# Retention layer: gate/value pair projection with one more Winograd chunk, and its final block sums moved from the Vector engine to accumulating DMAs

A Trainium2 kernel in Tile, reviewed for correctness before it was run.

## The reference

~~~python
import jax
import jax.numpy as jnp
from jax import lax
import numpy as np
D_MODEL = 2048
BATCH = 1
SEQ = 256
DEPTH = 2
N_A_LAYERS = DEPTH // 2
N_B_LAYERS = DEPTH - N_A_LAYERS
RMS_EPS = 1e-6
ROPE_BASE = 10000.0
RET_HEADS = 8
RET_QK_DIM = D_MODEL // RET_HEADS
RET_V_DIM = 2 * D_MODEL // RET_HEADS
RET_CHUNK = 128
MLA_HEADS = D_MODEL // 128
MLA_NOPE_DIM = 128
MLA_ROPE_DIM = 64
MLA_V_DIM = 128
MLA_KV_RANK = 512
MLA_Q_RANK = 3 * MLA_KV_RANK
ATTN_BLOCK = 128
D_FF = 4 * D_MODEL
kernel_name = "yoco_retention_mla_hybrid"
def rms_norm(x, gain):
    xf = x.astype(jnp.float32)
    y = xf * lax.rsqrt(jnp.mean(xf * xf, axis=-1, keepdims=True) + RMS_EPS)
    return (y * gain.astype(jnp.float32)).astype(x.dtype)
def rope_tables(positions, dim):
    inv_freq = 1.0 / (ROPE_BASE ** (jnp.arange(0, dim, 2, dtype=jnp.float32) / dim))
    ang = positions.astype(jnp.float32)[..., None] * inv_freq
    return jnp.cos(ang), jnp.sin(ang)
def apply_rope(x, cos, sin):
    half = x.shape[-1] // 2
    xf = x.astype(jnp.float32)
    x1, x2 = xf[..., :half], xf[..., half:]
    return jnp.concatenate([x1 * cos - x2 * sin, x2 * cos + x1 * sin], axis=-1).astype(x.dtype)
def retention(h, w_in, w_out, cos, sin):
    b, s, _ = h.shape
    H, dk, dv, C = RET_HEADS, RET_QK_DIM, RET_V_DIM, RET_CHUNK
    n_chunks = s // C
    proj = h @ w_in
    q, k, v, gate = jnp.split(proj, [H * dk, 2 * H * dk, 2 * H * dk + H * dv], axis=-1)
    q = apply_rope(q.reshape(b, s, H, dk), cos[:, :, None], sin[:, :, None]).astype(jnp.float32)
    k = apply_rope(k.reshape(b, s, H, dk), cos[:, :, None], sin[:, :, None]).astype(jnp.float32) * (dk ** -0.5)
    v = v.reshape(b, s, H, dv).astype(jnp.float32)
    def to_chunks(t):
        return t.reshape(b, n_chunks, C, H, t.shape[-1]).transpose(0, 3, 1, 2, 4)
    q, k, v = to_chunks(q), to_chunks(k), to_chunks(v)
    log_gamma = jnp.log1p(-jnp.exp2(-5.0 - jnp.arange(H, dtype=jnp.float32)))
    n = jnp.arange(C, dtype=jnp.float32)
    diff = n[:, None] - n[None, :]
    decay = jnp.where(diff >= 0, jnp.exp(jnp.maximum(diff, 0.0) * log_gamma[:, None, None]), 0.0)
    scores = jnp.einsum('bhcnd,bhcmd->bhcnm', q, k) * decay[None, :, None]
    o_intra = jnp.einsum('bhcnm,bhcme->bhcne', scores, v)
    xi = jnp.exp((n + 1.0)[None, :] * log_gamma[:, None])
    zeta = jnp.exp((C - 1.0 - n)[None, :] * log_gamma[:, None])
    chunk_decay = jnp.exp(C * log_gamma)[None, :, None, None]
    qs = (q * xi[None, :, None, :, None]).transpose(2, 0, 1, 3, 4)
    ks = (k * zeta[None, :, None, :, None]).transpose(2, 0, 1, 3, 4)
    vs = v.transpose(2, 0, 1, 3, 4)
    def step(state, inp):
        qc, kc, vc = inp
        out = jnp.einsum('bhnd,bhde->bhne', qc, state)
        state = chunk_decay * state + jnp.einsum('bhmd,bhme->bhde', kc, vc)
        return state, out
    state0 = jnp.zeros((b, H, dk, dv), jnp.float32)
    _, o_cross = lax.scan(step, state0, (qs, ks, vs))
    o = o_intra + o_cross.transpose(1, 2, 0, 3, 4)
    o = o.transpose(0, 2, 3, 1, 4).reshape(b, s, H, dv)
    o = o * lax.rsqrt(jnp.mean(o * o, axis=-1, keepdims=True) + RMS_EPS)
    o = o.reshape(b, s, H * dv).astype(h.dtype)
    return (jax.nn.silu(gate) * o) @ w_out
def mla_shared_kv(h, w_kv_down, kv_norm, w_kv_up, k_nope_norm, k_pe_norm, cos, sin):
    b, s, _ = h.shape
    down = h @ w_kv_down
    c_kv = rms_norm(down[..., :MLA_KV_RANK], kv_norm)
    k_pe = down[..., MLA_KV_RANK:]
    kv = (c_kv @ w_kv_up).reshape(b, s, MLA_HEADS, MLA_NOPE_DIM + MLA_V_DIM)
    k_nope = rms_norm(kv[..., :MLA_NOPE_DIM], k_nope_norm)
    v = kv[..., MLA_NOPE_DIM:]
    k_pe = apply_rope(rms_norm(k_pe, k_pe_norm), cos, sin)
    return k_nope, k_pe, v
def mla_attention(h, w_dq, q_norm, w_uq, q_nope_norm, q_pe_norm, w_o, k_nope, k_pe, v, cos, sin):
    b, s, _ = h.shape
    H = MLA_HEADS
    n_blocks = s // ATTN_BLOCK
    c_q = rms_norm(h @ w_dq, q_norm)
    q = (c_q @ w_uq).reshape(b, s, H, MLA_NOPE_DIM + MLA_ROPE_DIM)
    q_nope = rms_norm(q[..., :MLA_NOPE_DIM], q_nope_norm)
    q_pe = apply_rope(rms_norm(q[..., MLA_NOPE_DIM:], q_pe_norm), cos[:, :, None], sin[:, :, None])
    scale = (MLA_NOPE_DIM + MLA_ROPE_DIM) ** -0.5
    qn_b = q_nope.reshape(b, n_blocks, ATTN_BLOCK, H, MLA_NOPE_DIM).transpose(1, 0, 3, 2, 4)
    qp_b = q_pe.reshape(b, n_blocks, ATTN_BLOCK, H, MLA_ROPE_DIM).transpose(1, 0, 3, 2, 4)
    kpos = jnp.arange(s)
    def attend(args):
        i, qn, qp = args
        sc = jnp.einsum('bhqd,bkhd->bhqk', qn, k_nope) + jnp.einsum('bhqr,bkr->bhqk', qp, k_pe)
        sc = sc.astype(jnp.float32) * scale
        qpos = i * ATTN_BLOCK + jnp.arange(ATTN_BLOCK)
        sc = jnp.where(kpos[None, :] <= qpos[:, None], sc, -jnp.inf)
        p = jax.nn.softmax(sc, axis=-1).astype(v.dtype)
        return jnp.einsum('bhqk,bkhd->bqhd', p, v)
    o = lax.map(attend, (jnp.arange(n_blocks), qn_b, qp_b))
    o = o.transpose(1, 0, 2, 3, 4).reshape(b, s, H * MLA_V_DIM)
    return o @ w_o
def sq_relu_mlp(h, w1, w2):
    return jnp.square(jax.nn.relu(h @ w1)) @ w2
def setup_inputs(seed: int = 0) -> dict:
    key = jax.random.key(seed)
    ks = jax.random.split(key, 24)
    f32 = jnp.float32
    out_gain = (2.0 * DEPTH) ** -0.5
    def w(k, shape, fan_in, gain=1.0):
        return jax.random.normal(k, shape, f32) * (gain * fan_in ** -0.5)
    def g(k, shape):
        return 1.0 + 0.02 * jax.random.normal(k, shape, f32)
    nA, nB = N_A_LAYERS, N_B_LAYERS
    ret_in_width = 2 * RET_HEADS * RET_QK_DIM + 2 * RET_HEADS * RET_V_DIM
    x = jax.random.normal(ks[0], (BATCH, SEQ, D_MODEL), f32)
    offset = jax.random.randint(ks[1], (BATCH, 1), 0, 1024, dtype=jnp.int32)
    positions = offset + jnp.arange(SEQ, dtype=jnp.int32)[None, :]
    return {
        "x": x,
        "positions": positions,
        "norm_mix": g(ks[2], (DEPTH, D_MODEL)),
        "norm_mlp": g(ks[3], (DEPTH, D_MODEL)),
        "ret_w_in": w(ks[4], (nA, D_MODEL, ret_in_width), D_MODEL),
        "ret_w_out": w(ks[5], (nA, RET_HEADS * RET_V_DIM, D_MODEL), RET_HEADS * RET_V_DIM, out_gain),
        "kv_norm_in": g(ks[6], (D_MODEL,)),
        "mla_w_kv_down": w(ks[7], (D_MODEL, MLA_KV_RANK + MLA_ROPE_DIM), D_MODEL),
        "mla_kv_norm": g(ks[8], (MLA_KV_RANK,)),
        "mla_w_kv_up": w(ks[9], (MLA_KV_RANK, MLA_HEADS * (MLA_NOPE_DIM + MLA_V_DIM)), MLA_KV_RANK),
        "mla_k_nope_norm": g(ks[10], (MLA_NOPE_DIM,)),
        "mla_k_pe_norm": g(ks[11], (MLA_ROPE_DIM,)),
        "mla_w_dq": w(ks[12], (nB, D_MODEL, MLA_Q_RANK), D_MODEL),
        "mla_q_norm": g(ks[13], (nB, MLA_Q_RANK)),
        "mla_w_uq": w(ks[14], (nB, MLA_Q_RANK, MLA_HEADS * (MLA_NOPE_DIM + MLA_ROPE_DIM)), MLA_Q_RANK),
        "mla_q_nope_norm": g(ks[15], (nB, MLA_NOPE_DIM)),
        "mla_q_pe_norm": g(ks[16], (nB, MLA_ROPE_DIM)),
        "mla_w_o": w(ks[17], (nB, MLA_HEADS * MLA_V_DIM, D_MODEL), MLA_HEADS * MLA_V_DIM, out_gain),
        "mlp_w1": w(ks[18], (DEPTH, D_MODEL, D_FF), D_MODEL),
        "mlp_w2": w(ks[19], (DEPTH, D_FF, D_MODEL), D_FF, out_gain),
    }
def reference(x, positions, norm_mix, norm_mlp, ret_w_in, ret_w_out, kv_norm_in,
              mla_w_kv_down, mla_kv_norm, mla_w_kv_up, mla_k_nope_norm, mla_k_pe_norm,
              mla_w_dq, mla_q_norm, mla_w_uq, mla_q_nope_norm, mla_q_pe_norm, mla_w_o,
              mlp_w1, mlp_w2):
    ret_cos, ret_sin = rope_tables(positions, RET_QK_DIM)
    mla_cos, mla_sin = rope_tables(positions, MLA_ROPE_DIM)
    k_nope = k_pe = v = None
    for layer in range(DEPTH):
        if layer < N_A_LAYERS:
            h = rms_norm(x, norm_mix[layer])
            x = x + retention(h, ret_w_in[layer], ret_w_out[layer], ret_cos, ret_sin)
        else:
            j = layer - N_A_LAYERS
            if j == 0:
                k_nope, k_pe, v = mla_shared_kv(rms_norm(x, kv_norm_in), mla_w_kv_down, mla_kv_norm,
                                                mla_w_kv_up, mla_k_nope_norm, mla_k_pe_norm,
                                                mla_cos, mla_sin)
            h = rms_norm(x, norm_mix[layer])
            x = x + mla_attention(h, mla_w_dq[j], mla_q_norm[j], mla_w_uq[j], mla_q_nope_norm[j],
                                  mla_q_pe_norm[j], mla_w_o[j], k_nope, k_pe, v, mla_cos, mla_sin)
        x = x + sq_relu_mlp(rms_norm(x, norm_mlp[layer]), mlp_w1[layer], mlp_w2[layer])
    return x
_drawn_inputs = setup_inputs
def setup_inputs(seed=0):
    import zlib
    import numpy as np
    out = dict(_drawn_inputs(seed))
    spreads = {}
    factors = {'norm_mix': 4.4,
     'norm_mlp': 3.551,
     'kv_norm_in': 8.0,
     'mla_kv_norm': 8.0,
     'mla_k_nope_norm': 8.0,
     'mla_k_pe_norm': 8.0,
     'mla_q_norm': 8.0,
     'mla_q_nope_norm': 8.0,
     'mla_q_pe_norm': 8.0}
    for name, (base, spread) in spreads.items():
        noise = np.random.default_rng([zlib.crc32(name.encode()), seed]).standard_normal(out[name].shape)
        drawn = base * np.exp(spread * noise) if base else spread * noise
        out[name] = jnp.asarray(drawn.astype(out[name].dtype))
    for name, factor in factors.items():
        out[name] = (out[name] * factor).astype(out[name].dtype)
    return out
~~~

## The kernel before

This version passed the check below.

Parts that the change does not touch are left out, as marked.

~~~python
import itertools
import math
from contextlib import ExitStack
import numpy as np
import concourse.bass as bass
import concourse.tile as tile
from concourse import mybir
from concourse._compat import with_exitstack
F32 = mybir.dt.float32
F32R = mybir.dt.float32r
BF16 = mybir.dt.bfloat16
I32 = mybir.dt.int32
AF = mybir.ActivationFunctionType
ALU = mybir.AluOpType
AX = mybir.AxisListType
PSUM = bass.MemoryType.PSUM
class Firsts:
    def __init__(self, pairs):
        self.pairs = pairs
    def __len__(self):
        return len(self.pairs)
    def __getitem__(self, i):
        return self.pairs[i][0]
P = 128
NT = 2
S = NT * P
D = 2048
KD = D // P
NB = 4
EPS = 1e-6
RH, RDK, RDV = 8, 256, 512
NOPE, ROPE, MV, KVR, QR = 128, 64, 128, 512, 1536
KV_NBS, Q_NB = (320, 256), 384
GROUPS = (4, 4, 4, 4)
SEVEN = (3, 5, 7)
QUERY, FOUR = (3, 4, 6, 7), (3, 5, 6, 7)
PI = math.pi
G_MIX0, G_MLP0, G_KV, G_MIX1, G_MLP1 = 0, 16, 32, 48, 64
G_CKV, G_CQ, G_KN, G_QN, G_ALL = 80, 84, 96, 97, 98
C_INVR, C_INVM, C_MASK, C_ID, C_ALL = 0, 128, 160, 544, 672
MAGIC = 1.5 * 2.0**23
MAGIC_HI = 1.5 * 2.0**35
# ... lines 43 to 48 left out
def yoco(ctx: ExitStack, tc: tile.TileContext, a):
    nc = tc.nc
    pool = ctx.enter_context(tc.tile_pool(name="sb", bufs=1))
    psum = ctx.enter_context(tc.tile_pool(name="ps", bufs=1, space=PSUM))
    def f2k(shape, name, dtype=F32):
        return pool.tile([P, *shape], dtype, tag="f2k", bufs=14, name=name)
    def small(w, name):
        return pool.tile([P, w], F32, tag="small", bufs=36, name=name)
# ... lines 57 to 59 left out
    def bank(tag, shape, name):
        t = psum.tile([P, 512], F32, tag=tag, bufs=4 if tag == "acc" else 2, name=name)
        return shaped(t, shape)
    def two_banks(name):
        return psum.tile([P, 2, 512], F32, tag="at", bufs=1, name=name)
    def act_tile(name, dtype=F32R):
        return pool.tile([P, 2, 2, S], dtype, tag="act", bufs=24, name=name)
    queue = []
    clock, count = [0], itertools.count()
    def later(n, fn):
        queue.append((clock[0] + n, next(count), fn))
    def run_first():
# ... lines 72 to 74 left out
    def tick():
        clock[0] += 1
        while queue and min(q[0] for q in queue) <= clock[0]:
            run_first()
    def need(items, n):
        while len(items) < n:
            run_first()
    gains = pool.tile([P, G_ALL], F32, name="gains")
    cst = pool.tile([P, C_ALL], F32, name="cst")
    pos_i = pool.tile([P, NT], I32, name="pos_i")
    gpe = pool.tile([P, 2 * ROPE], F32, name="gpe")
# ... lines 86 to 88 left out
    neg_half = pool.tile([P, 16], F32, name="neg_half")
    nc.gpsimd.memset(neg_half, -0.5)
    warm = small(1, "warm")
    nc.scalar.copy(warm, neg_half[:, 0:1])
    dram = ctx.enter_context(tc.tile_pool(name="dr", bufs=1, space=bass.MemoryType.DRAM))
    x_home = [[dram.tile([P, 512], F32, name=f"xh_{t}_{b}") for b in range(NB)] for t in range(NT)]
    x = [[None] * NB for t in range(NT)]
    def x_tiles(name):
        def bring(b):
            both = act_tile(f"x_{name}{b}", F32)
            for t in range(NT):
                x[t][b] = both[:, t].rearrange("p i s -> p (i s)")
                nc.gpsimd.dma_start(x[t][b], x_home[t][b])
        for b in range(NB):
            later(2 * b, lambda b=b: bring(b))
    def to_home(c, p):
        for j in range(2):
            for t in range(NT):
                for part in c[t][j]:
                    nc.gpsimd.dma_start(x_home[t][2 * p + j], part, accum_op=ALU.add)
    def into_x(done, c, p):
        for j in range(2):
            later(2 * j, lambda j=j: done(2 * p + j, [c[t][j] for t in range(NT)]))
    def gain(col):
        return gains[:, col : col + 1]
    def rstd(total, n, w, name):
        m = small(w, f"{name}_m")
        nc.gpsimd.tensor_scalar(m, total, 1.0 / n, EPS, op0=ALU.mult, op1=ALU.add)
        r = small(w, f"{name}_r")
        nc.gpsimd.tensor_tensor(r, m, neg_half[:, :w], op=ALU.pow)
        return r
    def rstds(total, sizes, name):
# ... lines 121 to 123 left out
        for i, n in enumerate(sizes):
            nc.vector.tensor_scalar(view[:, :, i], total[:, :, i], 1.0 / n, EPS, op0=ALU.mult, op1=ALU.add)
        nc.gpsimd.tensor_tensor(r, m, neg_half[:, :w], op=ALU.pow)
        return r.rearrange("p (t i h) -> p t i h", t=NT, i=len(sizes))
    def square_sum(src, acc, name):
        junk = pool.tile([P, 512], BF16, tag="junk", bufs=1, name=f"{name}_sq")
        nc.scalar.activation(junk[:, : src.free_size()], src, AF.Square, accum_out=acc)
    def split(h, l, src, scale=None):
        if scale is None:
            nc.scalar.copy(h, src)
            nc.vector.tensor_tensor(l, src, h.bitcast(F32), op=ALU.subtract)
        else:
            nc.scalar.activation(h, src, AF.Copy, scale=scale)
            nc.vector.scalar_tensor_tensor(
                l, src, scale, h.bitcast(F32), op0=ALU.mult, op1=ALU.subtract
            )
    def split_act(v, src, scales=(None, None)):
# ... lines 141 to 151 left out
    def stream(w, chunk, cols, name, use, done=None, before=None):
        raw = pool.tile([P, 2048], F32, tag="raw", bufs=3, name=f"{name}_raw")
# ... lines 154 to 156 left out
        for half in range(2):
            wh = pool.tile([P, 1024], F32R, tag="wh", bufs=5, name=f"{name}_wh{half}")
            wl = pool.tile([P, 1024], F32R, tag="wl", bufs=5, name=f"{name}_wl{half}")
# ... lines 160 to 213 left out
    def quad(w, chunk, x, mm, name):
        raw = pool.tile([P, 2048], F32, tag="raw", bufs=3, name=f"{name}_raw")
# ... lines 216 to 221 left out
        def parts(src, n, part):
            wh = pool.tile([P, 1024], F32R, tag="wh", bufs=5, name=f"{name}_wh{part}")
            wl = pool.tile([P, 1024], F32R, tag="wl", bufs=5, name=f"{name}_wl{part}")
# ... lines 225 to 239 left out
        u = [pool.tile([P, 2, 512], F32, tag="us", bufs=2, name=f"{name}_u{i}") for i in range(2)]
        nc.vector.tensor_tensor(
            u[0], raw[:, 0:1024].rearrange("p (i n) -> p i n", i=2),
            raw[:, 1024:1536].unsqueeze(1).to_broadcast([P, 2, 512]), op=ALU.add,
        )
        nc.vector.tensor_tensor(u[1][:, 0], u[0][:, 0], raw[:, 512:1024], op=ALU.add)
        nc.vector.tensor_tensor(u[1][:, 1], u[1][:, 0], raw[:, 1536:], op=ALU.add)
        mm("p1", a(0, 0), b11)
        mm("c12", s(3), b22)
# ... lines 249 to 255 left out
        mm("p7", s(0), u3)
    def gemm_pair(w, chunk0, act, kinds, name, done):
        made = {}
        total, count = {}, {}
# ... lines 260 to 286 left out
    def pair_out(c, name, done):
# ... lines 288 to 291 left out
        v, u = (f2k([512], f"{name}_{i}") for i in "vu")
        nc.vector.tensor_tensor(v, c["p6"], o["p1"], op=ALU.add)
        nc.vector.tensor_tensor(u, c["p7"], v, op=ALU.add)
        def rest():
            nc.vector.tensor_tensor(v, o["p5"], v, op=ALU.subtract)
            nc.vector.tensor_tensor(o["p5"], o["p5"], u, op=ALU.subtract)
            done([[(o["c11"], o["p1"]), (o["c12"], v)], [(o["c21"], u), (o["c22"], o["p5"])]])
        later(1, rest)
    def summed(c):
        for row in c:
            for block in row:
                nc.vector.tensor_tensor(block[0], block[0], block[1], op=ALU.add)
        return [[block[0] for block in row] for row in c]
    def with_sums(blocks, name):
# ... lines 306 to 308 left out
        nc.vector.tensor_tensor(sums[:, 2], sums[:, 1], blocks[:, 0], op=ALU.subtract)
        nc.vector.tensor_tensor(sums[:, 3], blocks[:, 2], sums[:, 2], op=ALU.add)
        more = act_tile(f"{name}_more")
        split_act(more, sums.rearrange("p (j t) n -> p j (t n)", j=2))
# ... lines 313 to 324 left out
    def gemm_blocks(w, chunk_of, w_pair, act, nk, name, done):
# ... lines 326 to 332 left out
        for b in range(2):
            need(act, 2 * n)
            last_piece(w, chunk_of(b), first[b], parts, nk, 512, f"{name}{b}", lambda acc, b=b: done(b, acc))
        gemm_pair(w_pair, 0, act, [k in FOUR for k in range(8)], f"{name}p", lambda c: into_x(done, c, 1))
    def x_block_t(blocks, b, g0s, outs, name, sums):
        for k2 in range(2):
            tp = transposed(
                lambda t, j: blocks[t][:, (2 * k2 + j) * P : (2 * k2 + j + 1) * P], f"{name}_tp{b}{k2}"
            )
            for g0, out in zip(g0s, outs):
                scales = [gain(g0 + b * 4 + k2 * 2 + j) for j in range(2)]
                v = act_tile(f"{name}{g0}_{b}{k2}")
                if not sums or g0 == G_KV:
                    split_act(v, tp, scales)
                    out.append(v)
                elif 2 * b + k2 in sums:
                    u = f2k([2, S], f"{name}u_{b}{k2}")
                    for j in range(2):
                        nc.scalar.activation(u[:, j], tp[:, j], AF.Copy, scale=scales[j])
                    split_act(v, u)
                    out.append((v, with_sums(u, f"{name}{b}{k2}")))
                else:
                    split_act(v, tp, scales)
                    out.append((v, None))
    def x_rstd(ss, name):
        r = []
        for t in range(NT):
            tot = small(1, f"{name}_tot{t}")
            nc.vector.reduce_sum(tot, ss[t], axis=AX.X)
            r.append(rstd(tot, D, 1, f"{name}{t}"))
        return r
    def add_to_x(acc, b, ss, name):
        for t in range(NT):
            for part in acc[t] if isinstance(acc[t], tuple) else (acc[t],):
                nc.vector.tensor_tensor(x[t][b], part, x[t][b], op=ALU.add)
            if ss is not None:
                square_sum(x[t][b], ss[t][:, b : b + 1], f"{name}_{t}{b}")
    def into_next(ss, g0s, outs, r, name, sums=()):
        def done(b, acc):
            add_to_x(acc, b, ss, name)
            blocks = [x[t][b] for t in range(NT)]
            for t in range(NT):
                nc.gpsimd.dma_start(x_home[t][b], blocks[t])
            later(1, lambda: x_block_t(blocks, b, g0s, outs, name, sums))
            if b == NB - 1:
                r.extend(x_rstd(ss, name))
        return done
    c1, c2, c3 = _pi_parts()
    pos_f = pool.tile([P, NT], F32, name="pos_f")
    def sincos(inv, w, name):
        n = NT * w
        def f2k(shape, name):
            return shaped(act_tile(name, F32).rearrange("p j i s -> p (j i s)"), shape)
        ang = f2k([NT, w], f"{name}_ang")
        for t in range(NT):
            nc.gpsimd.tensor_scalar(ang[:, t], inv, pos_f[:, t : t + 1], None, op0=ALU.mult)
        flat = ang.rearrange("p t w -> p (t w)")
        k = f2k([2, n], f"{name}_k")
        for i in range(2):
            nc.gpsimd.tensor_scalar(k[:, i], flat, 1 / (2 * PI), 0.25 * i, op0=ALU.mult, op1=ALU.add)
        nc.gpsimd.tensor_scalar(k, k, MAGIC, -MAGIC, op0=ALU.add, op1=ALU.add)
        kh = f2k([2, n], f"{name}_kh")
        nc.gpsimd.tensor_scalar(kh, k, MAGIC_HI, -MAGIC_HI, op0=ALU.add, op1=ALU.add)
        kl = f2k([2, n], f"{name}_kl")
        nc.gpsimd.tensor_tensor(kl, k, kh, op=ALU.subtract)
        r = f2k([2, n], f"{name}_rr")
        both = flat.unsqueeze(1).to_broadcast([P, 2, n])
        part = f2k([2, n], f"{name}_part")
        def less(dst, src, kk, c):
            nc.gpsimd.tensor_scalar(part, kk, c, None, op0=ALU.mult)
            nc.gpsimd.tensor_tensor(dst, src, part, op=ALU.subtract)
        less(r, both, kh, c1)
        for kk, c in ((kl, c1), (kh, c2), (kl, c2), (k, c3)):
            less(r, r, kk, c)
        nc.gpsimd.tensor_scalar(r[:, 1], r[:, 1], PI / 2, None, op0=ALU.add)
        nc.gpsimd.tensor_scalar(k, r, 1 / (2 * PI), MAGIC, op0=ALU.mult, op1=ALU.add)
        nc.gpsimd.tensor_scalar(k, k, -MAGIC, None, op0=ALU.add)
        for c in (c1, c2 + c3):
            less(r, r, k, c)
        lim = 3.1415925
        nc.gpsimd.tensor_scalar(r, r, lim, -lim, op0=ALU.min, op1=ALU.max)
        def finish(zero):
            sc = f2k([2, n], f"{name}_sc")
            nc.scalar.activation(sc, r, AF.Sin, bias=zero)
            return sc.rearrange("p i (t w) -> p i t w", t=NT)
        return finish
    scale = (NOPE + ROPE) ** -0.5
    rope_tab = pool.tile([P, 2, S], F32, name="rope_tab")
    pe_tabs = [[pool.tile([P, 2, ROPE], F32, name=f"petab{t}{i}") for i in range(2)] for t in range(NT)]
    gqn = pool.tile([P, 1], F32, name="gqn")
    def mla_tables():
        sm = mla_sc[0](no_turn[0])
        for t in range(NT):
            for i, s in ((0, 1.0), (1, scale)):
                tab = pe_tabs[t][i]
                g = gpe[:, i * ROPE : (i + 1) * ROPE]
                for half in range(2):
                    cols = slice(half * 32, half * 32 + 32)
                    other = slice(32 - half * 32, 64 - half * 32)
                    nc.vector.scalar_tensor_tensor(
                        tab[:, 0, cols], sm[:, 1, t], s, g[:, cols], op0=ALU.mult, op1=ALU.mult
                    )
                    nc.vector.scalar_tensor_tensor(
                        tab[:, 1, cols], sm[:, 0, t], s * (2 * half - 1), g[:, other], op0=ALU.mult, op1=ALU.mult
                    )
    def ret_tables():
        nc.vector.tensor_copy(pos_f, pos_i)
        ret_sc.append(sincos(cst[:, C_INVR : C_INVR + 128], 128, "tr"))
    def scale_tables():
        r0.extend(x_rstd(ss0, "n0"))
        zero = small(1, "no_turn")
        nc.gpsimd.tensor_scalar(zero, r0[1], 0.0, None, op0=ALU.mult)
        no_turn.append(zero)
        sc = ret_sc[0](zero)
        scaled = f2k([2, NT, P], "tr_scaled")
        for t in range(NT):
            nc.vector.tensor_scalar(scaled[:, :, t], sc[:, :, t], r0[t], None, op0=ALU.mult)
        def turn():
            nc.scalar.copy(rope_tab, transposed(lambda t, j: scaled[:, j, t], "tr_tp"))
        later(2, turn)
    act0, sums0, r0, ret_sc, mla_sc, no_turn = [], [], [], [], [], []
    def first_inputs(c):
        t = f2k([2, S], f"x0t_{c}")
        nc.sync.dma_start(t, a["xt"][:, 2 * c : 2 * c + 2, :])
        v = act_tile(f"a0_{c}")
        split_act(v, t, [gain(G_MIX0 + 2 * c + j) for j in range(2)])
        act0.append(v)
        sums0.append(None)
        if c in SEVEN:
            def sum_up():
                for j in range(2):
                    nc.scalar.activation(t[:, j], t[:, j], AF.Copy, scale=gain(G_MIX0 + 2 * c + j))
                sums0[c] = with_sums(t, f"a0s_{c}")
            later(9 + c, sum_up)
    ss0 = [small(NB, f"ss0_{t}") for t in range(NT)]
    def x_in(t, b):
        return a["x"][t * P : (t + 1) * P, b * 512 : (b + 1) * 512]
    def load_x(b):
        for t in range(NT):
            x0 = f2k([512], f"x0_{t}{b}")
            nc.sync.dma_start(x0, x_in(t, b))
            square_sum(x0, ss0[t][:, b : b + 1], f"n0_{t}{b}")
            nc.gpsimd.dma_start(x_home[t][b], x0)
    def start(half):
        first_inputs(half)
        if half == 3:
            nc.sync.dma_start(pos_i, a["pos"])
            nc.sync.dma_start(cst, a["cst"])
            nc.sync.dma_start(gpe, a["gpe"])
        if half == 5:
            ret_tables()
        if half == 7:
            for b in range(NB):
                later(2 + b, lambda b=b: load_x(b))
            later(6, scale_tables)
            later(12, lambda: mla_sc.append(sincos(cst[:, C_INVM : C_INVM + 32], 32, "tm")))
            later(20, mla_tables)
    def ret_rope(acc, out, name, wait):
        u = f2k([2, S], f"{name}_u")
        for i in range(2):
            nc.scalar.copy(u[:, i], acc[i][:, S:])
            nc.vector.tensor_tensor(u[:, i], acc[i][:, 0:S], u[:, i], op=ALU.add)
        def rotate():
            q = f2k([2, S], f"{name}_q")
            v = f2k([2, S], f"{name}_v")
            cos = rope_tab[:, 1].unsqueeze(1).to_broadcast([P, 2, S])
            nc.vector.tensor_tensor(q, u, cos, op=ALU.mult)
            for i in range(2):
                nc.vector.tensor_tensor(v[:, i], u[:, 1 - i], rope_tab[:, 0], op=ALU.mult)
            nc.vector.tensor_tensor(q[:, 0], q[:, 0], v[:, 0], op=ALU.subtract)
            nc.vector.tensor_tensor(q[:, 1], q[:, 1], v[:, 1], op=ALU.add)
            out.append(q)
        later(wait, rotate)
    def ret_scores(h, qk, out):
        dec = f2k([S], f"dec{h}")
        nc.sync.dma_start(dec, a["decay"][h])
        def go():
            q, k = qk
            sc = bank("tp", [3 * P], f"sc{h}")
            for m in range(NT):
                dst = sc[:, m * S : m * S + S - m * P]
                for j in range(2):
                    nc.tensor.matmul(dst, k[:, j, m * P : (m + 1) * P], q[:, j, m * P : S], start=j == 0, stop=j == 1)
            st = f2k([3 * P], f"st{h}")
            nc.vector.tensor_tensor(st[:, 0:S], sc[:, 0:S], dec, op=ALU.mult)
            nc.vector.tensor_tensor(st[:, S:], sc[:, S:], dec[:, 0:P], op=ALU.mult)
            sh = f2k([3 * P], f"sh{h}", F32R)
            sl = f2k([3 * P], f"sl{h}", F32R)
            split(sh, sl, st)
            out.extend((sh, sl))
        return go
    def ret_out(h, s, v, gate, y_act):
        o = two_banks(f"o{h}")
        ys = []
        for t in range(NT):
            for m in range(t + 1):
                lo = m * S + (t - m) * P
                sh, sl = (i[:, lo : lo + P] for i in s)
                vh, vl = v[m]
                nc.tensor.matmul(o[:, t], sh, vh, start=m == 0, stop=False)
                nc.tensor.matmul(o[:, t], sh, vl, start=False, stop=False)
                nc.tensor.matmul(o[:, t], sl, vh, start=False, stop=m == t)
        for t in range(NT):
            so = small(1, f"so{h}{t}")
            square_sum(o[:, t], so, f"o{h}{t}")
            ro = rstd(so, RDV, 1, f"o{h}{t}")
            y = f2k([512], f"y{h}{t}")
            nc.vector.scalar_tensor_tensor(y, o[:, t], ro, gate[t], op0=ALU.mult, op1=ALU.mult)
            ys.append(y)
        def turn():
            for k2 in range(2):
                tp = transposed(lambda t, j: ys[t][:, (2 * k2 + j) * P : (2 * k2 + j + 1) * P], f"ytp{h}{k2}")
                yt = act_tile(f"y{h}{k2}")
                more = None
                if len(y_act) in (SEVEN if h < RH // 2 else SEVEN[1:]):
                    u = f2k([2, S], f"yu{h}{k2}")
                    nc.scalar.copy(u, tp)
                    split_act(yt, u)
                    more = with_sums(u, f"y{h}{k2}")
                else:
                    split_act(yt, tp)
                y_act.append((yt, more))
        later(2, turn)
    ss = [small(NB, f"ss1_{t}") for t in range(NT)]
    act, r = [], []
    into_n1 = into_next(ss, [G_MLP0], [act], r, "n1", SEVEN)
    halves = [[], []]
    def ret_projected(h, qk, gate, v, s):
        wait = 0 if h else 8
        def keyed(acc):
            ret_rope(acc, qk, f"rk{h}", max(wait - 4, 0))
            later(max(wait - 4, 0) + (2 if h else 1), ret_scores(h, qk, s))
        gemm_t(a["ret_w_qk"], h * 2, act0, KD, f"rq{h}", lambda acc: ret_rope(acc, qk, f"rq{h}", max(wait - 2, 0)))
        gemm_t(a["ret_w_qk"], (RH + h) * 2, act0, KD, f"rk{h}", keyed)
    def ret_valued(src, h, s, v, gate):
        for t in range(NT):
            vh = f2k([512], f"vh{h}{t}", F32R)
            vl = f2k([512], f"vl{h}{t}", F32R)
            split(vh, vl, src[t], r0[t])
            v.append((vh, vl))
        later(1, lambda: ret_out(h, s, v, gate, halves[h // 4]))
    def ret_out_half(i):
        w = a["ret_w_out"]
        if i:
            x_tiles("ro")
        for p in range(2):
            first = SEVEN[1:] if i else SEVEN
            def done(c, p=p):
                into_x(into_n1, c, p) if i else to_home(c, p)
            gemm_pair(w, p * 16 + 8 * i, halves[i], [k in first for k in range(8)], f"ro{i}{p}", done)
    for h in range(RH):
        qk, gate, v, s = [], [], [], []
        if h == 0:
            def gated(acc, gate=gate):
                src = [f2k([512], f"gate_raw{t}") for t in range(NT)]
                for t in range(NT):
                    nc.scalar.copy(src[t], acc[t])
                def silu():
                    for t in range(NT):
                        g = f2k([512], f"gate0{t}")
                        nc.scalar.activation(g, src[t], AF.Silu, scale=r0[t])
                        gate.append(g)
                later(8, silu)
            gemm(a["ret_w_gv0"], 0, act0, KD, 512, "rg0", gated, start)
            ret_projected(h, qk, gate, v, s)
            gemm(
                a["ret_w_gv0"], 4, act0, KD, 512, "rv0",
                lambda acc, v=v, s=s, gate=gate: ret_valued(acc, 0, s, v, gate),
            )
            continue
        def paired(c, h=h, gate=gate, v=v, s=s):
            c = summed(c)
            for t in range(NT):
                nc.scalar.activation(c[t][0], c[t][0], AF.Silu, scale=r0[t])
                gate.append(c[t][0])
            ret_valued([c[t][1] for t in range(NT)], h, s, v, gate)
        ret_projected(h, qk, gate, v, s)
        if h == RH // 2:
            ret_out_half(0)
        need(r0, NT)
        while None in [sums0[k] for k in SEVEN]:
            run_first()
        gemm_pair(a["ret_w_gv"], (h - 1) * 8, list(zip(act0, sums0)), [k in SEVEN for k in range(8)], f"rp{h}", paired)
    ret_out_half(1)
    def mlp(layer, act, r, done):
        w1, w2 = a[f"mlp_w1_{layer}"], a[f"mlp_w2_{layer}"]
        f0 = 0
        for gi, nf in enumerate(GROUPS):
            hid, blocks = [], []
            kinds = [i in SEVEN for i in range(2 * nf)]
            last = gi == len(GROUPS) - 1
            def up(c, p, hid=hid, blocks=blocks):
                need(r, NT)
                c = summed(c)
                for t in range(NT):
                    for i in range(2):
                        nc.scalar.activation(c[t][i], c[t][i], AF.Relu, scale=r[t])
                def turn(i):
                    for q in (2 * i, 2 * i + 1):
                        name = f"hid{layer}_{p}{q}"
                        tp = transposed(
                            lambda t, j: c[t][q // 2][:, (q % 2 * 2 + j) * P : (q % 2 * 2 + j + 1) * P], f"{name}_tp"
                        )
                        u = f2k([2, S], f"{name}_u")
                        nc.scalar.activation(u, tp, AF.Square)
                        v = act_tile(name)
                        split_act(v, u)
                        blocks.append((v, with_sums(u, name) if len(blocks) in SEVEN else None))
                        hid.append(v)
                later(0, lambda: turn(0))
                later(1, lambda: turn(1))
            for p in range(f0 // 2, (f0 + nf) // 2):
                seven = SEVEN if p else SEVEN[1:]
                gemm_pair(
                    w1, p * 8, act, [i in seven for i in range(8)], f"u{layer}_{p}", lambda c, p=p, up=up: up(c, p)
                )
            if last:
                x_tiles(f"mlp{layer}")
            for p in range(2):
                if last and p:
                    for b in (2, 3):
                        need(hid, 2 * nf)
                        gemm(
                            a[f"mlp_w2t_{layer}"], (b - 2) * nf, hid, 4 * nf, 512, f"d{layer}_{gi}{b}",
                            lambda acc, b=b: done(b, acc),
                        )
                    continue
                def add(c, p=p, last=last):
                    into_x(done, c, p) if last else to_home(c, p)
                gemm_pair(w2, p * 32 + 2 * f0, blocks, kinds, f"d{layer}_{gi}{p}", add)
            f0 += nf
    ss = [small(NB, f"ss2_{t}") for t in range(NT)]
    act_kv, act_q, r2 = [], [], []
    mlp(0, act, r, into_next(ss, [G_KV, G_MIX1], [act_kv, act_q], r2, "n2", QUERY))
    need(r2, 2)
    def pe_rope(dst, u, src, t, i, heads):
        def tab(j, lo, n):
            return pe_tabs[t][i][:, j, lo : lo + n].unsqueeze(1).to_broadcast([P, heads, n])
        nc.vector.tensor_tensor(dst, src, tab(0, 0, 64), op=ALU.mult)
        nc.vector.tensor_tensor(u[:, :, 0:32], src[:, :, 32:64], tab(1, 0, 32), op=ALU.mult)
        nc.vector.tensor_tensor(u[:, :, 32:64], src[:, :, 0:32], tab(1, 32, 32), op=ALU.mult)
        nc.vector.tensor_tensor(dst, dst, u, op=ALU.add)
    down = [[], []]
    sck = [small(2, f"sck{t}") for t in range(NT)]
    rc, ckv = [], []
    kpe_t = pool.tile([P, 2, S], F32R, name="kpe_t")
    def downed(acc, b):
        for t in range(NT):
            d = f2k([KV_NBS[b]], f"down{t}{b}")
            nc.scalar.activation(d, acc[t], AF.Copy, scale=r2[t])
            down[t].append(d)
            square_sum(d[:, 0:S], sck[t][:, b : b + 1], f"ck{t}{b}")
        if b == 0:
            return
        kps = []
        for t in range(NT):
            tot = small(1, f"cktot{t}")
            nc.vector.reduce_sum(tot, sck[t], axis=AX.X)
            rc.append(rstd(tot, KVR, 1, f"ck{t}"))
            spe = small(1, f"spe{t}")
            raw = down[t][0][:, S:]
            square_sum(raw, spe, f"kpe{t}")
            rp = rstd(spe, ROPE, 1, f"kpe{t}")
            kp = f2k([2, 2, ROPE], f"kp{t}")
            nc.vector.tensor_scalar(kp[:, 1, 1], raw, rp, None, op0=ALU.mult)
            pe_rope(kp[:, 0, 0:1], kp[:, 1, 0:1], kp[:, 1, 1:2], t, 0, 1)
            parts = f2k([2, 2, ROPE], f"kpp{t}", F32R)
            for i in range(2):
                nc.scalar.copy(parts[:, 0, i], kp[:, 0, 0])
            nc.vector.tensor_tensor(parts[:, 1, 0], kp[:, 0, 0], parts[:, 0, 0].bitcast(F32), op=ALU.subtract)
            nc.vector.memset(parts[:, 1, 1].bitcast(F32), 0.0)
            kps.append(parts.bitcast(F32))
        def turn():
            tp = transposed(lambda t, j: kps[t][:, j].rearrange("p h c -> p (h c)"), "kpe_tp")
            nc.scalar.copy(kpe_t, tp)
            for k2 in range(2):
                tp = transposed(lambda t, j: down[t][k2][:, j * P : (j + 1) * P], f"ckvtp{k2}")
                v = act_tile(f"ckv{k2}")
                split_act(v, tp, [gain(G_CKV + 2 * k2 + j) for j in range(2)])
                ckv.append(v)
        later(2, turn)
    for b in range(2):
        gemm(a[f"mla_w_kv_down_{b}"], 0, act_kv, KD, KV_NBS[b], f"kd{b}", lambda acc, b=b: downed(acc, b))
    ssq = [small(3, f"ssq{t}") for t in range(NT)]
    cq, rq = [], []
    def queried(acc, b):
        cqb = []
        for t in range(NT):
            c = f2k([512], f"cq{b}{t}")
            nc.scalar.activation(c, acc[t], AF.Copy, scale=r2[t])
            square_sum(c, ssq[t][:, b : b + 1], f"cq{b}{t}")
            cqb.append(c)
            if b == 2:
                tot = small(1, f"cqtot{t}")
                nc.vector.reduce_sum(tot, ssq[t], axis=AX.X)
                rq.append(rstd(tot, QR, 1, f"cq{t}"))
        def turn():
            for k2 in range(2):
                tp = transposed(lambda t, j: cqb[t][:, (2 * k2 + j) * P : (2 * k2 + j + 1) * P], f"cqtp{b}{k2}")
                v = act_tile(f"cq{b}{k2}")
                split_act(v, tp, [gain(G_CQ + b * 4 + 2 * k2 + j) for j in range(2)])
                cq.append(v)
        later(1, turn)
    def queried_pair(c):
        c = summed(c)
        for j in range(2):
            queried([c[t][j] for t in range(NT)], j)
    gemm_pair(a["mla_w_dqp"], 0, act_q, [k in QUERY for k in range(8)], "dqp", queried_pair)
    gemm(a["mla_w_dq"], 8, [v for v, _ in act_q], KD, 512, "dq2", lambda acc: queried(acc, 2))
    k_t, v_s, vs = [], [], []
    def keyed(acc, b):
# ... lines 744 to 749 left out
        for t in range(NT):
            src = acc[t].rearrange("p (h c) -> p h c", h=2)
            k = f2k([2, 2, NOPE], f"kn{b}{t}")
            nc.scalar.activation(k[:, 0], src[:, :, 0:NOPE], AF.Copy, scale=rc[t])
            nc.scalar.activation(vt[:, t], src[:, :, NOPE:], AF.Copy, scale=rc[t])
            nc.vector.tensor_tensor(k[:, 1], k[:, 0], k[:, 0], op=ALU.mult)
            nc.vector.reduce_sum(s2[:, t, 0], k[:, 1], axis=AX.X)
# ... lines 757 to 763 left out
        def turn():
# ... lines 765 to 767 left out
            k_t.append(kt)
        later(2, turn)
    for b in range(8):
        gemm(a["mla_w_kv_up"], b, ckv, 4, 512, f"ku{b}", lambda acc, b=b: keyed(acc, b))
    nc.vector.tensor_scalar(gqn, gain(G_QN), scale, None, op0=ALU.mult)
    o_act = []
    def query(acc, b):
        qr, qu = [], []
        sq = small(4 * NT, f"sq{b}").rearrange("p (t i h) -> p t i h", t=NT, i=2)
        for t in range(NT):
            q = f2k([2, 192], f"qs{b}{t}")
            nc.scalar.activation(q.rearrange("p h c -> p (h c)"), acc[t], AF.Copy, scale=rq[t])
            u = f2k([2, 192], f"qu{b}{t}")
            nc.scalar.activation(u.rearrange("p h c -> p (h c)"), acc[t], AF.Square, scale=rq[t])
            nc.vector.reduce_sum(sq[:, t, 0], u[:, :, 0:NOPE], axis=AX.X)
            nc.vector.reduce_sum(sq[:, t, 1], u[:, :, NOPE:], axis=AX.X)
# ... lines 784 to 801 left out
        def turn():
            tp = transposed(lambda t, j: qr[t][0][:, j, 0:NOPE], f"qntp{b}")
            raw = f2k([2, S], f"qt{b}")
            nc.scalar.activation(raw, tp, AF.Copy, scale=gqn)
            qt = [f2k([2, S], f"qt{b}{i}", F32R) for i in range(2)]
            split(qt[0], qt[1], raw)
            tp = transposed(lambda t, j: qr[t][1][:, j].rearrange("p i c -> p (i c)"), f"qptp{b}")
            qpe = f2k([2, S], f"qpe{b}", F32R)
            nc.scalar.copy(qpe, tp)
            later(3, lambda: score(b, qt, qpe))
        later(3, turn)
    def score(b, qt, qpe):
        sc = two_banks(f"s{b}")
# ... lines 815 to 827 left out
        for t in range(NT):
            cols = slice(t * P, t * P + (t + 1) * P)
            cut = mask[:, cols].unsqueeze(1).to_broadcast([P, 2, (t + 1) * P])
            nc.vector.tensor_tensor(p[t], sc[:, :, cols], cut, op=ALU.add)
        neg = small(4, f"mx{b}")
        den = small(4, f"den{b}")
# ... lines 834 to 842 left out
        for t in range(NT):
            for hh in range(2):
                i = 2 * t + hh
                view = p[t][:, hh]
                nc.scalar.activation(view, view, AF.Copy, scale=inv[:, i : i + 1])
        def turn():
            pt = []
            for hh in range(2):
# ... lines 851 to 855 left out
                pt.append(o)
            later(2, lambda: values(b, pt))
        later(3, turn)
    def values(b, pt):
        o = bank("tp", [2, S], f"ao{b}")
# ... lines 861 to 863 left out
        v = act_tile(f"ot{b}")
        if b in FOUR:
            u = f2k([2, S], f"ou{b}")
            nc.scalar.copy(u, o)
# ... lines 868 to 877 left out
    gemm_blocks(
        a["mla_w_o"], lambda b: b * 4, a["mla_w_op"], o_act, KD, "wo", into_next(ss, [G_MLP1], [act], r, "n3", SEVEN)
    )
    def finish(b, acc):
# ... lines 882 to 884 left out
    mlp(1, act, r, finish)
    while queue:
        run_first()
def _chunks(w, nb, kb=4):
# ... lines 889 to 913 left out
def kernel(**inputs):
# ... lines 915 to 932 left out
    arrays = {
# ... lines 934 to 941 left out
        "ret_w_gv0": _chunks(gv[:, 0].reshape(D, 2 * RDV), RDV),
        "ret_w_gv": _quads(gv[:, 1:].reshape(D, (RH - 1) * 2 * RDV)),
        "ret_w_out": _quads(g["ret_w_out"][0]),
        "mla_w_kv_up": _chunks(g["mla_w_kv_up"], 512),
# ... lines 946 to 960 left out
    aps = {
        n: nc.dram_tensor(f"in_{n}", v.shape, mybir.dt.from_np(v.dtype), kind="ExternalInput").ap()
        for n, v in arrays.items()
    }
    aps["out"] = nc.dram_tensor("out_0", (S, D), F32, kind="ExternalOutput").ap()
# ... lines 966 to 970 left out
~~~

## The change

The gate and value projections of heads 1 to 7 now use the seven-product form on four of their eight K chunks (`FOUR`) instead of three. The activation sums for chunk 6 are therefore prepared at the start with the others. The four closing additions of each pair leave the Vector engine and become SBUF-to-SBUF accumulating DMAs on the GpSimd queue. The SiLU and value split that consume the sums run one tick later, in `landed`, so that the DMAs have time to finish.

~~~diff
--- before.py
+++ after.py
@@ -457,9 +457,9 @@
         v = act_tile(f"a0_{c}")
         split_act(v, t, [gain(G_MIX0 + 2 * c + j) for j in range(2)])
         act0.append(v)
         sums0.append(None)
-        if c in SEVEN:
+        if c in FOUR:
             def sum_up():
                 for j in range(2):
                     nc.scalar.activation(t[:, j], t[:, j], AF.Copy, scale=gain(G_MIX0 + 2 * c + j))
                 sums0[c] = with_sums(t, f"a0s_{c}")
@@ -600,20 +600,23 @@
                 lambda acc, v=v, s=s, gate=gate: ret_valued(acc, 0, s, v, gate),
             )
             continue
         def paired(c, h=h, gate=gate, v=v, s=s):
-            c = summed(c)
-            for t in range(NT):
-                nc.scalar.activation(c[t][0], c[t][0], AF.Silu, scale=r0[t])
-                gate.append(c[t][0])
-            ret_valued([c[t][1] for t in range(NT)], h, s, v, gate)
+            for t, j in ((0, 0), (1, 0), (0, 1), (1, 1)):
+                nc.gpsimd.dma_start(c[t][j][0], c[t][j][1], accum_op=ALU.add)
+            def landed():
+                for t in range(NT):
+                    nc.scalar.activation(c[t][0][0], c[t][0][0], AF.Silu, scale=r0[t])
+                    gate.append(c[t][0][0])
+                ret_valued([c[t][1][0] for t in range(NT)], h, s, v, gate)
+            later(1, landed)
         ret_projected(h, qk, gate, v, s)
         if h == RH // 2:
             ret_out_half(0)
         need(r0, NT)
-        while None in [sums0[k] for k in SEVEN]:
+        while None in [sums0[k] for k in FOUR]:
             run_first()
-        gemm_pair(a["ret_w_gv"], (h - 1) * 8, list(zip(act0, sums0)), [k in SEVEN for k in range(8)], f"rp{h}", paired)
+        gemm_pair(a["ret_w_gv"], (h - 1) * 8, list(zip(act0, sums0)), [k in FOUR for k in range(8)], f"rp{h}", paired)
     ret_out_half(1)
     def mlp(layer, act, r, done):
         w1, w2 = a[f"mlp_w1_{layer}"], a[f"mlp_w2_{layer}"]
         f0 = 0
~~~

## The check

The check is the build for the chip, then a run in the instruction-level simulator with its race detector on. The run must end, and the outputs must be finite and agree with the reference within bounds. The ways it can end:

A. it passes
B. a data race: two accesses to the same memory (SBUF, PSUM or DRAM) that nothing orders, a PSUM bank conflict among them
C. a semaphore race: a wait that different increments can meet, or an increment or clear that is not ordered with a wait and can change what the wait sees
D. deadlock or hang: instructions wait on each other for ever, whether the build finds the cycle, the simulator stops, or the run times out
E. NaN or inf turns up in an output or on the way
F. wrong values: finite, but they differ from the reference by more than the check allows
G. a read of memory that was never written or still holds another tile's data, or an access out of bounds
H. the build refuses the kernel: no space, an operand or instruction that the hardware rules do not allow, or a check of the builder such as low-precision accumulation
I. the chip stops the program with an error

## The review, before the run

**Accumulating DMAs, ordering.** Each destination `c[t][j][0]` (c11, c21, c12, c22) is written by the evacuation in `pair_out`. The DMA then adds to it, and after that `AF.Silu` or `split` reads it. Each source (p1, u, v, p5) gets its last write in `pair_out` or in `rest`, before `done(...)`. All of these are pool tiles in code order, so Tile derives the waits. `later(1, landed)` only shifts emission and is not the ordering. The four destinations and four sources are eight different tiles, so no two accumulates share bytes.

**Legality.** The Trainium skill's page "DMA: Bandwidth & Descriptors" allows accumulate only on the GpSimd path and forbids DMA access to PSUM. The issuer is `nc.gpsimd`. `to_home` already sends every one of these parts by DMA, so all eight are in SBUF and acceptable to an accumulating fp32 DMA. What is new is an SBUF destination, and that page discusses accumulating into SBUF as an ordinary case.

**Indexing.** `summed` returned `block[0]` per block. The new code uses `c[t][0][0]` for the gate and `c[t][1][0]` for the value, which are the same tiles. `landed` closes over its own call's `c`, and `h`, `gate`, `v`, `s` are bound as defaults.

**Chunk sets.** All three uses move together: the `if c in FOUR` producer, the `while None in ...` guard and the `kinds` list. `sums0[6]` is therefore filled before use. `t` and `c` are locals of `first_inputs`, so the closures do not mix. The `_quads` layout does not depend on `kinds`, since `ret_w_out` is consumed with two different sets. `FOUR` already runs in `wo`, which covers adjacent seven-product quads for `us`, `wh` and `wl`.

**f2k, 14 slots, code order.** `x0t_6` now lives until its `sum_up`. The start-up peak is about 10: three x0t, two gates, rq u/q/v, rk u and dec.
- At the end of a pair: six copies + v + u + sh + sl = 10.
- After the DMAs: 6.
- In `landed`: at most 9.
- In `ret_out`: 8 plus two y = 10.
- With the next head's rotation overlapping: at most 13.

**act, 24 slots.** a0 takes 8 and the sums 4. `halves[0]` takes 8 + 3, giving 23 where it was 22. `halves[1]` starts after `ret_out_half(0)` has consumed the first half. The `tr` scratch is finished before `tm` starts, and `tm` on top of a0 and sums stays under 20.

**PSUM and the extra tick (least trusted).** The delay moves `ret_out` from +2 to +3 ticks after a pair ends, and its `turn` from +4 to +5. For heads 1 to 6 the next work is `ret_projected`, whose gemms have their own banks, so nothing collides.

Head 7 is followed at once by `ret_out_half(1)`. Its seven-product chunks start at k=5 (`SEVEN[1:]`) and probably take the `tp` and `at` banks until the pair ends. If `turn` needed `tp` after k=5 had taken it, the build would find a slot deadlock. With one tick per quad, at least five ticks precede the products of k=5, so the +5 job still comes first, though with no slack. Two ticks per quad would leave ample room. The tick placement is in omitted lines, so this is an inference. `two_banks` at +3 is safe.

**Queue.** The pair products in `mlp` depend on queued work, so `gemm_pair` must call `need`. The extra job is run that way if ticks do not reach it. For heads 1 to 7 `s` is filled long before `ret_out`.

**Numerics.** The fp32 sums are unchanged. One more seven-product chunk adds a little rounding, of a kind already accepted in `wo` and `dqp`, with the h/l split intact. No new uninitialised read appears.

Chances: A 0.78, B 0.02, C 0.01, D 0.09, E 0.01, F 0.04, G 0.01, H 0.03, I 0.01.
Forecast: A

## The result

The version deadlocked.

~~~text
DeadlockException: Deadlock detected!
Tile rq0_v_740 (needed by I-742, InstTensorTensor from kernel.py::501) is waiting for a slot of tag 'f2k' of pool 'sb' (bufs=14); all of that tag's slots are held by dec0_552, gate00_735, gate01_737, rk0_u_547, rq0_q_739, rq0_u_436, vh00_727, vh01_731, vl00_728, vl01_732, x0t_3_176, x0t_5_231, x0t_6_288, x0t_7_315.
Tile rp1_c11_1092 (needed by I-1093, InstMatmult from kernel.py::277) is waiting for a slot of tag 'acc' of pool 'ps' (bufs=4); all of that tag's slots are held by rk1_acc0_900, rk1_acc1_901, rq1_acc0_753, rq1_acc1_754.
Tile rp12_wh1_1176 (needed by I-1178, InstTensorCopy from kernel.py::133) is waiting for a slot of tag 'wh' of pool 'sb' (bufs=5); all of that tag's slots are held by rp10_wh0_1088, rp10_wh1_1108, rp11_wh0_1126, rp11_wh1_1142, rp12_wh0_1160.
Tile rp15_raw_1273 (needed by I-1274, InstDMACopy from kernel.py::216) is waiting for a slot of tag 'raw' of pool 'sb' (bufs=3); all of that tag's slots are held by rp12_raw_1158, rp13_raw_1192, rp14_raw_1239.
If the tiles on a line above must be live at the same time, raise bufs= for their tag or give some of them another tag.
  line 969, in kernel: with tile.TileContext(nc) as tc:
~~~

## The repair

A later version passed the same check. Against the failing version:

~~~diff
--- before.py
+++ after.py
@@ -454,21 +454,23 @@
     def first_inputs(c):
         t = f2k([2, S], f"x0t_{c}")
         nc.sync.dma_start(t, a["xt"][:, 2 * c : 2 * c + 2, :])
         v = act_tile(f"a0_{c}")
         split_act(v, t, [gain(G_MIX0 + 2 * c + j) for j in range(2)])
         act0.append(v)
         sums0.append(None)
         if c in FOUR:
             def sum_up():
+                again = f2k([2, S], f"x0s_{c}")
+                nc.sync.dma_start(again, a["xt"][:, 2 * c : 2 * c + 2, :])
                 for j in range(2):
-                    nc.scalar.activation(t[:, j], t[:, j], AF.Copy, scale=gain(G_MIX0 + 2 * c + j))
-                sums0[c] = with_sums(t, f"a0s_{c}")
+                    nc.scalar.activation(again[:, j], again[:, j], AF.Copy, scale=gain(G_MIX0 + 2 * c + j))
+                sums0[c] = with_sums(again, f"a0s_{c}")
             later(9 + c, sum_up)
     ss0 = [small(NB, f"ss0_{t}") for t in range(NT)]
     def x_in(t, b):
         return a["x"][t * P : (t + 1) * P, b * 512 : (b + 1) * 512]
     def load_x(b):
         for t in range(NT):
             x0 = f2k([512], f"x0_{t}{b}")
             nc.sync.dma_start(x0, x_in(t, b))
             square_sum(x0, ss0[t][:, b : b + 1], f"n0_{t}{b}")
~~~

## Why

**Fault.** `if c in FOUR:` adds chunk 6 to the chunks whose input tile stays alive. In `sum_up`, `t` is the `x0t_{c}` tile itself, scaled in place and passed to `with_sums`. So each such tile keeps its `f2k` slot from `first_inputs` until `later(9 + c, sum_up)` has run. `x0t_6` did not live that long before the change.

**When it is tight.** The lines that call `tick` are left out. One tick per raw chunk fits the tile numbers, and the counts below rest on it.
- The gate projection of head 0 takes 4 ticks, `rq0` 2, `rk0` 2 and `rv0` 4, ending at 4, 6, 8 and 12.
- `later(8, silu)` falls due at 4+8 = 12. With `wait` 8, the rotation of `rq0` falls due at 6+6 = 12 and that of `rk0` at 8+4 = 12.
- `ret_valued` runs as `rv0` ends. The printed numbers agree: `vh00_727` to `vl01_732`, `gate00_735`, `gate01_737`, `rq0_q_739`, `rq0_v_740`.
- Chunk c is loaded at tick c//2, so the `sum_up` jobs for 3, 5, 6 and 7 fall due at 13, 16, 18 and 19, all later.

**Slots.** When `rotate` for `rq0` writes `v`, the held tiles are `x0t` ×4, `rq0_u`, `rk0_u`, `dec0`, `vh`/`vl` ×4, two gates and `rq0_q`: 4+1+1+1+4+2+1 = 14. That is exactly the tool's list, and `v` is the fifteenth. With `SEVEN` it was 13+1 = 14, which fitted with nothing to spare.

**The cycle.** All fourteen holders are written before `rq0_v` in code order.
- `rq0_u` is released by this same rotation.
- `rk0_u` is released by the next rotation, which needs two more `f2k` tiles.
- `rq0_q` and `dec0` are released by `ret_scores`, which follows both rotations.
- Gates and values are released by `ret_out`, which needs the scores.
- The `x0t` tiles are released by `sum_up`, later in code order.

The lines that allocate `sums` in `with_sums` are left out. Its indexing gives four blocks of 128 floats, an `f2k` size, and such a tile would queue behind `rq0_v`. That would explain why work running ahead did not free `x0t_3`.

**The other lines of the message follow.** `rq1` and `rk1` hold `acc` because `ret_rope` needs `f2k` for its `u`. `rp1_c11` therefore gets no bank, and the weight tiles of `rp1` pile up in `wh` and `raw`.

**Repair.** `again` is a new short-lived tile, loaded afresh from `a["xt"]` inside `sum_up`; the two following lines use it. The last reader of `x0t_{c}` is now `split_act`, at load time. All four leave the critical tick, and 15 becomes 11. This cures the lifetime, including the lack of slack in the version that passed. The price is a second load of four chunks.

**Unrelated.** The accumulating DMAs and `landed` play no part: head 0 takes the `continue` path, and `rp1_c11`, which `paired` of head 1 needs, had no bank. The repair leaves them unchanged and passes.

**Not settled.** It is not shown whether 15 bufs would have been enough or would fit (not run).

## On a chip

No harm can reach a chip, because no program is produced: the exception is raised while the kernel is built, at `with tile.TileContext(nc) as tc:`. This rests on the tool message. The fault is one of slot allocation, found by the builder.

## The review in hindsight

The step that went wrong reads: "The start-up peak is about 10: three x0t, two gates, rq u/q/v, rk u and dec." The sentence before it says that `x0t_6` now lives until its `sum_up`, yet the sum still counts three `x0t` tiles. It also leaves out the four `vh`/`vl` tiles of head 0, although `ret_valued` makes them and `ret_out` reads them only a tick later. Ten plus one plus four is 15, against `bufs=14`.

Such a sum holds only if these lifetimes do not meet. The delays in the code argue otherwise. The review used one tick per quad for head 7; the same rule for head 0 puts the silu and both rotations at tick 12, just as `rv0` ends, and the earliest `sum_up` at 13. The waits of 8, 6 and 4 all end there. That count could be made from the printed lines with the tick rule already assumed.

D was given 0.09, but for another place: the `tp` bank after head 7. The distrust went to PSUM and the extra tick, while the one-word change of a set, which lengthened a tile's life, was passed after a loose sum.

## What to carry to other kernels

When a change adds one member to a set that decides how long a tile lives, list every tile of that tag that is live at the busiest moment, by name, and compare with `bufs`. Put deferred jobs on one clock first: delays that look unrelated may fall on the same tick. A version that passes may have no slot to spare. If data is needed again much later and its source is unchanged, loading it again is one way to avoid holding a slot throughout.
